# A change to a kernel

A Trainium2 kernel in raw Bass. Each change is traced through the code before it is run; then its result is given, and at the end why.

## The inputs

From the reference program:

~~~python
D_MODEL = 1024
BATCH = 1
SEQ = 1024
DEPTH = 2
DEC_BATCH = 8
DEC_SEQ = 4
PAST_LEN = 256
PAGE_SIZE = 128
N_A_LAYERS = DEPTH // 2
N_B_LAYERS = DEPTH - N_A_LAYERS
D_RNN = D_MODEL
N_RG_BLOCKS = 8
RG_BLOCK = D_RNN // N_RG_BLOCKS
RG_CONV_W = 4
RG_C = 8.0
HEAD_DIM = 64
N_HEADS = D_MODEL // (2 * HEAD_DIM)
D_K = N_HEADS * 2 * HEAD_DIM
D_V = N_HEADS * 2 * HEAD_DIM
ATTN_SCALE = HEAD_DIM ** -0.5
D_FF = 3 * D_MODEL
FFN_CONV_W = 3
N_BUCKETS = 32
MAX_DISTANCE = 128
Q_BLOCK = 128
EPS = 1e-6
NEG_INF = -1e30
kernel_name = 'yoco_rglru_diffattn_step'
~~~

The reference program's inputs, by name, type and shape:

~~~text
x_prompt: float32 [1, 1024, 1024]
x_sample: float32 [8, 4, 1024]
state_rglru_h: float32 [1, 8, 1024]
state_rglru_conv: float32 [1, 8, 3, 1024]
state_ffn_conv: float32 [2, 8, 2, 6144]
cache_k: float32 [20, 128, 8, 2, 64]
cache_v: float32 [20, 128, 8, 128]
page_table: int32 [8, 2]
rel_bias: float32 [32, 8]
norm_mix: float32 [2, 1024]
norm_ffn: float32 [2, 1024]
final_norm: float32 [1024]
rg_w_in: float32 [1, 1024, 2048]
rg_conv_w: float32 [1, 4, 1024]
rg_conv_b: float32 [1, 1024]
rg_w_a: float32 [1, 8, 128, 128]
rg_b_a: float32 [1, 1024]
rg_w_x: float32 [1, 8, 128, 128]
rg_b_x: float32 [1, 1024]
rg_lambda: float32 [1, 1024]
rg_w_out: float32 [1, 1024, 1024]
kv_norm: float32 [1024]
w_kv: float32 [1024, 2048]
attn_w_q: float32 [1, 1024, 1024]
lam_q1: float32 [1, 64]
lam_k1: float32 [1, 64]
lam_q2: float32 [1, 64]
lam_k2: float32 [1, 64]
attn_subln: float32 [1, 128]
attn_w_o: float32 [1, 1024, 1024]
ffn_w_up: float32 [2, 1024, 6144]
ffn_conv_w: float32 [2, 3, 6144]
ffn_conv_b: float32 [2, 6144]
ffn_w_down: float32 [2, 3072, 1024]
~~~

## The kernel

This version passes the check below. Parts that the changes do not touch are left out, as marked.

~~~python
from contextlib import ExitStack
import numpy as np
import concourse.bass as bass
from concourse import mybir
P = 128
D = 1024
KT = D // P
SEQ = 1024
NB, NS = 8, 4
TS = NB * NS
T = SEQ + TS
NCH = 3
CH = T // NCH
# ... lines 14 to 17 left out
NH = 8
# ... lines 19 to 32 left out
U_A = U_F0 + F_UNITS
U_O = U_A + 3 * NH
U_F1 = U_O + KT
NU = U_F1 + F_UNITS
A_RG = 0
A_OUT = A_RG + 4 * KT
A_F0 = A_OUT + KT
F_ACCS = 12 * GROUPS
A_A = A_F0 + F_ACCS
A_O = A_A + 2
A_F1 = A_O + KT
# ... lines 44 to 57 left out
def accs_after():
# ... lines 59 to 72 left out
    out += [A_O + o + 1 for o in range(KT)]
# ... lines 74 to 91 left out
SCOLS = TS + PAST
TILES = (0, 7, 1, 6, 2, 5, 3, 4)
STEPS = NH * 8
LEAD = 16
RATE = 9
PRODUCTS = (3 * NH - 2) * NCH * KT
# ... lines 98 to 101 left out
def filled(g):
    return min(LEAD + RATE * (g + 1), PRODUCTS)
def chunks_by(g, more):
    return min(LEAD + RATE * g + more, PRODUCTS) // KT
def ring_order():
    order = []
    for g in range(STEPS + 3):
        h, t = divmod(g, 8)
        if 2 <= g < STEPS + 2:
            order += [("w", g - 2, b) for b in range(halves(g - 2))]
        if g < STEPS and t == 2:
            order += [("v", h, 0), ("v", h, 1), ("v", h, 2)]
        if g < STEPS and t in (0, 2, 4):
            order.append((("scores", "weights", "output")[t // 2], h))
        if g < STEPS and t == 5:
            order.append(("turned", h))
        if g >= 3:
# ... lines 119 to 125 stand in the diff
def program(nc, I, O, S):
    F32, F32R, I32 = mybir.dt.float32, mybir.dt.float32r, mybir.dt.int32
    ALU, ACT = mybir.AluOpType, mybir.ActivationFunctionType
    X_AXIS = mybir.AxisListType.X
    with ExitStack() as ctx:
        top = [(nc.sbuf_base + 63) // 64 * 64]
        def at(name, shape, dt, offset):
# ... lines 133 to 139 left out
        X = sb("x", [P, KT, T])
# ... lines 141 to 143 left out
        XNH = sb("xn_hi", [P, KT, T], F32R)
        XNL = sb("xn_lo", [P, KT, T], F32R)
# ... lines 146 to 148 left out
        WHI = sb("w_hi", [P, 2, KT, P], F32R)
        WLO = sb("w_lo", [P, 2, KT, P], F32R)
# ... lines 151 to 153 left out
        IDENT = sb("ident", [P, P])
        EPSC = sb("eps", [P, 1])
        CARRY = sb("carriers", [P, 11])
# ... lines 157 to 162 left out
        SUBG = sb("subln_scaled", [P, 1])
# ... lines 164 to 186 left out
        TAB = at("bias_table", [BUCKETS + 1, NH], F32, a0 + 2048)
        HOT = at("one_hot", [BUCKETS + 1, LINE], F32, a0 + 4096)
        BLN = at("bias_line", [NH, LINE], F32, a0 + 4096 + 4 * LINE)
        HHI = at("h_hi", [P, 4, T], F32R, a0)
        HLO = at("h_lo", [P, 4, T], F32R, a0 + 16 * T)
# ... lines 192 to 209 left out
        V = [yr(f"v{p}", [P, KT, P]) for p in range(2)]
# ... lines 211 to 213 left out
        WTS = [zr(f"w_t{p}", [P, 512 + 512 * p]) for p in range(2)]
# ... lines 215 to 229 left out
        SOUT = fr("sample_out", [P, SBB, P])
# ... lines 231 to 237 left out
        PS = ctx.enter_context(nc.psum_tensor("psum", [P, 8, 512], F32))
        def sem(name):
            return ctx.enter_context(nc.semaphore(name))
        w_in = [sem("w_in0"), sem("w_in1")]
        w_hi, w_lo = sem("w_hi"), sem("w_lo")
        g_in = [sem("g_in0"), sem("g_in1")]
        g_hi, g_lo = sem("g_hi"), sem("g_lo")
        acc_done = sem("acc_done")
        acc_free = [sem("acc_free0"), sem("acc_free1")]
        sq_done, sum_done, sum_mm, root_done = (
            sem(n) for n in ("sq_done", "sum_done", "sum_mm", "root_done"))
        nhi_done, nlo_done, xn_free, yt_done = (
            sem(n) for n in ("nhi_done", "nlo_done", "xn_free", "yt_done"))
        x_in = [sem(f"x_in{k}") for k in range(KT)]
        c_in, lam_in, tab_in, rst_in, fst_in = (
            sem(n) for n in ("c_in", "lam_in", "tab_in", "rst_in", "fst_in"))
        pool_const, act_const, dve_const, scal_done = (
            sem(n) for n in ("pool_const", "act_const", "dve_const", "scal_done"))
        line_mm, line_read, row_out, line_out = (
            sem(n) for n in ("line_mm", "line_read", "row_out", "line_out"))
        rec_state, rec_tap, rec_used, xc_ready, xch_ready, xcl_ready, gel_ready, s_ready, sqrt_ready, h_done, y_done = (
            sem(n) for n in ("rec_state", "rec_tap", "rec_used", "xc_ready", "xch_ready", "xcl_ready",
                             "gel_ready", "s_ready", "sqrt_ready", "h_done", "y_done"))
        FS = [{n: sem(f"{n}{i}") for n in ("u_state", "u_used", "tap_done", "vc_ready", "gc_ready", "gg_ready",
                                           "hf_ready", "hh_ready", "hl_ready", "tail_out")}
              for i in range(2)]
        x_out, x_back = sem("x_out"), sem("x_back")
        w_gain = sem("w_gain")
        chunk_done, raw_done = sem("chunk_done"), sem("raw_done")
        qkh_done, qkl_done = sem("qkh_done"), sem("qkl_done")
        q_zero, qs_done, ks_done = sem("q_zero"), sem("qs_done"), sem("ks_done")
        kv_out = [sem("kv_out0"), sem("kv_out1")]
        ev_done, ev_free = sem("ev_done"), [sem("ev_free0"), sem("ev_free1")]
        bias_in = [sem("bias_in0"), sem("bias_in1")]
        s_done, ttr_done, e_done, wc_done = (
# ... lines 273 to 284 stand in the diff
        block = ctx.enter_context(nc.Block())
        def col(c, n=None):
            return COL[:, c:c + 1] if n is None else COL[:, bass.ds(n + c, 1)]
        XCS = (Z[0], XC1)
        def as_acc(line):
            return line.rearrange("p (c t) -> p c t", c=NCH)
        def acc(a):
            s = a % 2
            return PS[:, 3 * s:3 * s + 3, 0:CH]
# ... lines 294 to 302 left out
        def wait_acc(eng, a, i=None, m=0):
            eng.wait_ge(acc_done, val(a + 1, i, m))
# ... lines 305 to 309 left out
        def bank(e):
            return 6 + EV[e] % 2
        def wait_event(eng, *e):
            eng.wait_ge(ev_done, EV[e] + 1)
        def wait_event_read(eng, *e):
            eng.wait_ge(ev_free[EV[e] % 2], EV[e] // 2 + 1)
# ... lines 316 to 318 left out
        def wait_raw(eng, n):
            if n < 2:
                wait_read(eng, A_A + n)
            else:
                eng.wait_ge(raw_done, 3 * (n - 1))
# ... lines 324 to 333 left out
        def _(sp):
            def load_weights(s, u):
                sp.dma_start(WRAW[:, s], I["w"][bass.ds(u, 1)].rearrange("u p k f -> p (u k) f")
                             ).then_inc(w_in[s], 16)
            def pairs(lo, hi):
                for u in range(lo, hi):
                    sp.wait_ge(w_lo, u - 1)
                    load_weights(u % 2, u)
            def load_gates(n):
                if n >= 2:
                    sp.wait_ge(g_lo, n - 1)
                sp.dma_start(GRAW[:, n % 2], I["gates"][n]).then_inc(g_in[n % 2], 16)
            load_weights(0, 0)
            sp.dma_start(COL[:, :], I["columns"]).then_inc(c_in, 16)
# ... lines 348 to 356 left out
            def strip(h):
                line = S["line"][h:h + 1, P - 1:P - 1 + P * (LINE - 1)]
                sp.dma_start(BIAS[:, h % 2], line.rearrange("h (p m) -> p (h m)", m=LINE - 1)[:, 0:SEQ]
                             ).then_inc(bias_in[h % 2], 16)
            def sample_bias(h):
                for r in range(NS):
                    off = REL0 - PAST - r
                    sp.dma_start(SBI[r:P:NS, TS:SCOLS + NS],
                                 S["row"][h:h + 1, off:off + NKEY].to_broadcast([P // NS, NKEY])
                                 ).then_inc(sb_in, 16)
            def key_pages(h):
                for c in range(NB * NPG):
                    sp.dma_start(KC[:, c], I["cache_k"][bass.ds(page[c], 1), :, h:h + 1, :].rearrange(
                        "n d h s -> d (n h s)")).then_inc(kc_in, 16)
            def value_pages(h):
                for c in range(NB * NPG):
                    sp.dma_start(VC[:, c], I["cache_v"][bass.ds(page[c], 1), :, h:h + 1, :].rearrange(
                        "n s h e -> s (n h e)")).then_inc(vc_in, 16)
            pairs(U_A, U_A + 2)
            sp.wait_ge(line_out, 16)
# ... lines 377 to 379 left out
            sp.dma_start(PT[:, :], I["page_table"]).then_inc(pages_in, 16)
            sp.dma_start(SMK[:, :], I["sample_rows"]).then_inc(mask_in, 16)
            pairs(U_A + 2, U_A + 4)
            sp.wait_ge(pages_in, 16)
            page = [sp.value_load(PT[0:1, c:c + 1], min_val=0, max_val=NPOOL - 1)
                    for c in range(NB * NPG)]
            sp.wait_ge(x_out, 16)
# ... lines 387 to 389 left out
            for h in range(NH):
# ... lines 391 to 393 left out
                if h + 1 < NH:
                    wait_event(sp, "scores", h)
                    key_pages(h + 1)
                    wait_event_read(sp, "scores", h)
                    sample_bias(h + 1)
                if 3 * h + 7 < 3 * NH:
                    pairs(U_A + 3 * h + 7, U_A + 3 * h + 8)
                if h + 1 < NH:
                    wait_event(sp, "output", h)
                    value_pages(h + 1)
                if 0 < h < NH - 1:
                    sp.wait_ge(ttr_done, 16 * h)
# ... lines 406 to 419 stand in the diff
                sp.dma_start(O["y"][:, k, :], Y[:, k, :]).then_inc(y_out, 16)
            sp.wait_ge(y_out, 16 * KT)
            sp.wait_ge(rg_out, 32)
            for s in range(2):
                sp.wait_ge(kv_out[s], outs_by(3 * NH - 2 + s))
                sp.wait_ge(FS[s]["tail_out"], 16)
        @block.gpsimd
        def _(pool):
# ... lines 428 to 433 left out
            def split(u, used, i=None, m=0, stride=0):
                s = u % 2
                if used:
                    pool.wait_ge(acc_done, val(used, i, stride))
                pool.wait_ge(w_in[s], val(16 * (u // 2 + 1), i, 8 * m))
                pool.tensor_scalar(WHI[:, s], WRAW[:, s], 1.0, 0.0, ALU.mult, ALU.add
                                   ).then_inc(w_hi, 1)
                pool.wait_ge(w_hi, val(u + 1, i, m))
                pool.tensor_tensor(WLO[:, s], WRAW[:, s], WHI[:, s].bitcast(F32), ALU.subtract
                                   ).then_inc(w_lo, 1)
# ... lines 444 to 459 left out
            def gates(n):
                if n >= 2:
                    pool.wait_ge(acc_done, acc_diag(n - 2) + 2)
# ... lines 463 to 479 left out
            def split_scaled(n):
                u = U_A + n
                s = u % 2
                if n < 4:
                    pool.wait_ge(acc_done, AFTER[u - 2])
                else:
                    pool.wait_ge(chunk_done, 3 * (n - 3))
# ... lines 487 to 492 left out
                pool.tensor_scalar(WHI[:, s], WRAW[:, s], 1.0, 0.0, ALU.mult, ALU.add
                                   ).then_inc(w_hi, 1)
                pool.wait_ge(w_hi, u + 1)
                pool.tensor_tensor(WLO[:, s], WRAW[:, s], WHI[:, s].bitcast(F32), ALU.subtract
                                   ).then_inc(w_lo, 1)
# ... lines 498 to 515 left out
            for j in range(2):
                pool.wait_ge(chunk_done, 3 * (3 * NH + j - 3))
                split(U_O + j, 0)
            turns(U_O + 2, 2, KT // 2 - 1)
            ffn(U_F1)
        @block.tensor
        def _(pe):
            def product(s, k, a, hi, lo, start, stop, whi=WHI, wlo=WLO):
                for w, r, first, final in ((whi, hi, True, False), (wlo, hi, False, False),
                                           (whi, lo, False, True)):
                    for c in range(NCH):
                        last = pe.matmul(PS[:, 3 * (a % 2) + c, 0:CH], w[:, s, k, :],
                                         r[:, c * CH:(c + 1) * CH],
                                         start=start and first, stop=stop and final)
                return last
            def unit(u, a, i=None, m=0, stride=0, lows=None, release=False):
                pe.wait_ge(w_lo, val(u + 1, i, m))
                wait_room(pe, a, i, stride)
                for k in range(KT):
                    if lows is not None:
                        pe.wait_ge(nlo_done, lows + k + 1)
                    last = product(u % 2, k, a, XNH[:, k, :], XNL[:, k, :], k == 0, k == KT - 1)
                    if release and k < KT - 1:
                        last.then_inc(xn_free, 1)
                last.then_inc(acc_done, 1)
# ... lines 541 to 549 left out
            def bias_line():
                pe.wait_ge(tab_in, 32)
                pe.wait_ge(dve_const, 1)
                for c in range(2):
                    last = pe.matmul(PS[0:NH, 6 + c, :], TAB[:, :], HOT[:, c * 512:(c + 1) * 512],
                                     start=True, stop=True)
                last.then_inc(line_mm, 1)
                pe.wait_ge(line_read, 1)
            def diag(n):
                pe.wait_ge(g_lo, n + 1)
                pe.wait_ge(xcl_ready, n + 1)
                for g in range(2):
                    a = acc_diag(n) + g
                    wait_room(pe, a)
                    product(n % 2, g, a, XCH[:, :], XCL[:, :], True, True, GHI, GLO
                            ).then_inc(acc_done, 1)
            pe.wait_ge(pool_const, 4)
            for k in range(KT):
                pe.wait_ge(nlo_done, k + 1)
                for j in range(2):
                    if k == 0:
                        pe.wait_ge(w_lo, j + 1)
                    last = product(j, k, acc_rec(j), XNH[:, k, :], XNL[:, k, :], k == 0, k == KT - 1)
                    if k == KT - 1:
                        last.then_inc(acc_done, 1)
# ... lines 575 to 584 left out
            for k in range(KT):
                pe.wait_ge(nlo_done, KT + k + 1)
                for j in range(2):
                    if k == 0:
                        pe.wait_ge(w_lo, U_OUT + j + 1)
                        wait_room(pe, A_OUT + j)
                    last = product(j, k, A_OUT + j, XNH[:, k, :], XNL[:, k, :], k == 0, k == KT - 1)
                    if k == KT - 1:
                        last.then_inc(acc_done, 1)
# ... lines 594 to 598 left out
            def ffn(l, u0, a0, lows, norm):
# ... lines 600 to 604 left out
                def down(u, a, g, i=None):
                    pe.wait_ge(FS[l]["hl_ready"], val(2 * g + 2, i, 4))
                    for o in range(KT):
                        s = (u + o // 4) % 2
                        if o % 4 == 0:
                            pe.wait_ge(w_lo, val(u + o // 4 + 1, i, 12))
                        wait_room(pe, a + o, i, 24)
                        for t in range(2):
                            h = 2 * (g % 2) + t
                            last = product(s, 2 * (o % 4) + t, a + o, HHI[:, h, :], HLO[:, h, :],
                                           t == 0, t == 1)
                        last.then_inc(acc_done, 1)
# ... lines 617 to 631 left out
            def fill(n):
                for j in range(pos[0], min(pos[0] + n, PRODUCTS)):
                    q, k = divmod(j, KT)
                    m, c = divmod(q, NCH)
                    if j == 0:
                        wait_read(pe, A_A)
                    if q >= 2 and k == 0:
                        pe.wait_ge(raw_done, q - 1)
                    if c == 0 and k == 0:
                        pe.wait_ge(w_lo, U_A + 2 + m + 1)
                    s, cols = (U_A + m) % 2, slice(c * CH, (c + 1) * CH)
                    pe.matmul(PS[:, q % 2, 0:CH], WHI[:, s, k, :], XNH[:, k, cols],
                              start=(k == 0), stop=False)
                    pe.matmul(PS[:, q % 2, 0:CH], WLO[:, s, k, :], XNH[:, k, cols],
                              start=False, stop=False)
                    last = pe.matmul(PS[:, q % 2, 0:CH], WHI[:, s, k, :], XNL[:, k, cols],
                                     start=False, stop=(k == KT - 1))
                    if k == KT - 1:
                        last.then_inc(chunk_done, 1)
                pos[0] = min(pos[0] + n, PRODUCTS)
            def open_event(*e):
                if EV[e] >= 2:
                    pe.wait_ge(ev_free[EV[e] % 2], EV[e] // 2)
                return bank(e)
            def scores(g):
# ... lines 657 to 661 left out
                if g:
                    pe.wait_ge(ttr_done, 2 * g)
                for b in range(0, n, 512):
                    w = min(512, n - b)
                    for j, (q, k) in enumerate(((QHI, KHI), (QLO, KHI), (QHI, KLO))):
                        for c in range(2):
                            rows = slice(c * HD, (c + 1) * HD)
                            last = pe.matmul(PS[:, 2 + 2 * c + b // 512, 0:w],
                                             q[p][rows, i * P:(i + 1) * P], k[p][rows, b:b + w],
                                             start=(j == 0), stop=(j == 2))
                            if j == 2 and b + w == n:
                                last.then_inc(s_done, 1)
            def turn_weights(g):
                pe.wait_ge(wc_done, g + 1)
                for half in range(halves(g)):
                    z = open_event("w", g, half)
                    for b in range(4 * half, min(4 * half + 4, tile_of(g) + 1)):
                        last = pe.transpose(PS[:, z, (b % 4) * P:(b % 4 + 1) * P],
                                            PR0[g % 4][:, b * P:(b + 1) * P], IDENT[:, :])
                    last.then_inc(ev_done, 1)
            def values(g):
                i, p = tile_of(g), g // 8 % 2
                wait_weights_read(pe, g)
                if g % 8 == 0:
                    wait_event_read(pe, "v", g // 8, 1)
                z = open_event("o", g)
                for b in range(i + 1):
                    last = pe.matmul(PS[:, z, 0:P], WTS[g % 2][:, b * P:(b + 1) * P], V[p][:, b, :],
                                     start=(b == 0), stop=(b == i))
                last.then_inc(ev_done, 1)
            def turn_values(h):
                n = 3 * h + 2
                wait_raw(pe, n)
                for half in range(2):
                    z = open_event("v", h, half)
                    for b in range(4):
                        j = 4 * half + b
                        last = pe.transpose(PS[:, z, b * P:(b + 1) * P],
                                            RAW[n % 2][:, j * P:(j + 1) * P], IDENT[:, :])
                    last.then_inc(ev_done, 1)
                z = open_event("v", h, 2)
                pe.transpose(PS[0:TS, z, 0:P], RAW[n % 2][:, SEQ:T], IDENT[:, :]).then_inc(ev_done, 1)
            def sample_scores(h):
# ... lines 705 to 713 left out
                for bb in range(SBB):
                    for j in range(SG):
                        b = SG * bb + j
                        last = pe.matmul(PS[32 * j:32 * (j + 1), z, TS:SCOLS],
# ... lines 718 to 720 left out
                last.then_inc(ev_done, 1)
            def sample_weights(h):
# ... lines 723 to 725 left out
                for g in range(NPG):
                    last = pe.transpose(PS[:, z, (g + 1) * P:(g + 2) * P],
                                        SPR[:, TS + g * P:TS + (g + 1) * P], IDENT[:, :])
                last.then_inc(ev_done, 1)
            def sample_output(h):
# ... lines 731 to 733 left out
                z = open_event("output", h)
                for bb in range(SBB):
                    for g in range(NPG + 1):
                        for j in range(SG):
                            w = SW[:, g, :] if g < NPG else SWN[:, :]
                            v = VC[:, NPG * (SG * bb + j) + g, :] if g < NPG else VS[:, :]
                            last = pe.matmul(PS[32 * j:32 * (j + 1), z, P * bb:P * (bb + 1)], w, v,
                                             start=(g == 0), stop=(g == NPG))
                last.then_inc(ev_done, 1)
            def sample_turn(h):
                wait_event_read(pe, "output", h)
                z = open_event("turned", h)
                for bb in range(SBB):
                    last = pe.transpose(PS[:, z, P * bb:P * (bb + 1)], SOUT[:, bb, :], IDENT[:, :])
                last.then_inc(ev_done, 1)
            def turn_output(h, half):
                pe.wait_ge(on_done, h + 1)
                z = open_event("ot", h, half)
                for b in range(4):
# ... lines 753 to 767 stand in the diff
                scores(g)
                fill(RATE // 3)
                if g >= 2:
                    turn_weights(g - 2)
                if t == 2:
                    turn_values(h)
                fill(RATE // 3)
# ... lines 775 to 777 left out
                    sample_weights(h)
                if t == 4:
                    sample_output(h)
                if t == 5:
                    sample_turn(h)
                if g >= 3:
                    values(g - 3)
# ... lines 785 to 808 stand in the diff
            wait_event_read(pe, "ot", NH - 1, 1)
            ffn(1, U_F1, A_F1, 5 * KT, 3)
            wait_read(pe, A_F1 + F_ACCS - 1)
            norm_sum(4)
        @block.scalar
        def _(act):
            step = Steps(act, act_step)
            def square(r, k):
                if k >= 2:
                    act.wait_ge(sum_done, KT * r + k - 1)
                act.activation(Z[k % 2][:, 0:T], X[:, k, :], ACT.Square).then_inc(sq_done, 1)
            def high(gain, k):
                act.activation(XNH[:, k, :], X[:, k, :], ACT.Copy, scale=col(gain + k)
                               ).then_inc(nhi_done, 1)
            def root(r):
                act.wait_ge(sum_mm, 2 * r + 1)
                act.activation(RINV[:, 0:SEQ].rearrange("p (b t) -> p b t", b=2), PS[:, 6:8, :],
                               ACT.Sqrt, bias=EPSC[:, :], scale=1.0 / D).then_inc(root_done, 1)
                act.wait_ge(sum_mm, 2 * r + 2)
                act.activation(RINV[:, SEQ:T], PS[:, 6, 0:TS], ACT.Sqrt, bias=EPSC[:, :],
                               scale=1.0 / D).then_inc(root_done, 1)
# ... lines 830 to 841 left out
            for k in range(KT):
                act.dma_start(X[:, k, :], I["x"][:, k, :]).then_inc(x_in[k], 16)
# ... lines 844 to 849 left out
            def bias_line():
                act.wait_ge(line_mm, 1)
                act.activation(BLN[:, 0:SEQ].rearrange("h (c n) -> h c n", c=2), PS[0:NH, 6:8, :],
                               ACT.Copy, scale=-1.0).then_inc(line_read, 1)
                act.wait_ge(line_read, 1)
                act.wait_ge(dve_const, 3)
                act.dma_start(S["row"], BLN[:, :]).then_inc(row_out, 16)
# ... lines 857 to 863 left out
            act.activation(SPT[:, 1], SPT[:, 0], ACT.Exp, scale=-1.0).then_inc(act_const, 1)
# ... lines 865 to 870 left out
            def tap(n):
                act.wait_ge(rec_used, n + 1)
                act.activation(samples(Z[4], RW - 1)[:, :, 0:RW - 1], RST[:, n], ACT.Copy
# ... lines 874 to 877 left out
                act.activation(Z[6][:, 0:m], Z[4][:, 0:m], ACT.Identity, scale=col(C_RGW + n),
                               bias=col(C_RGB + n)).then_inc(rec_tap, 1)
            def xc_high(n):
# ... lines 881 to 883 left out
                act.activation(XCH[:, :], XCS[n % 2][:, 0:T], ACT.Copy).then_inc(xch_ready, 1)
# ... lines 885 to 888 left out
            def recurrence(n):
# ... lines 890 to 892 left out
                act.activation(as_acc(Z[6][:, 0:T]), acc(acc_diag(n)), ACT.Tanh, scale=0.5,
# ... lines 894 to 896 left out
                act.activation(as_acc(Z[1][:, 0:T]), acc(acc_diag(n) + 1), ACT.Tanh, scale=0.5,
                               bias=HBX[:, n:n + 1]).then_inc(acc_free[(acc_diag(n) + 1) % 2], 1)
                wait_read(act, acc_diag(n))
                act.activation(Z[2][:, 0:T], Z[6][:, 0:T], ACT.Tanh, scale=SP2[:, n:n + 1],
                               bias=SP2[:, n:n + 1]).then_inc(s_ready, 1)
                act.activation(Z[3][:, 0:T], Z[6][:, 0:T], ACT.Exp, scale=SPM[:, n:n + 1],
# ... lines 903 to 905 left out
            def y_high(k):
                act.wait_ge(y_done, k + 1)
                act.wait_ge(xn_free, k + 1) if k < KT - 1 else wait_acc(act, acc_gate(KT - 1))
                act.activation(XNH[:, k, :], Y[:, k, :], ACT.Copy).then_inc(nhi_done, 1)
# ... lines 910 to 926 left out
            act.dma_start(S["line"].rearrange("h (p i) -> p h i", p=P),
                          S["row"].unsqueeze(0).to_broadcast([P, NH, LINE])).then_inc(line_out, 16)
            act.dma_start(O["rg_conv"], RTAIL[:, :, :, :]).then_inc(rg_out, 16)
            act.dma_start(O["rg_h"], HTAIL[:, :, :]).then_inc(rg_out, 16)
            def ffn(l, a0):
                q = FS[l]
                TMP = (Z[6], Z[3])
                def up(g, i=None):
                    for t in range(2):
                        f = 2 * g + t
                        for v in range(2):
# ... lines 938 to 943 left out
                            act.activation(samples(Z[4 + v], FW - 1)[:, :, 0:FW - 1], src, ACT.Copy
# ... lines 945 to 954 left out
                            act.activation(TMP[v][:, 0:m], Z[4 + v][:, 0:m], ACT.Identity,
                                           scale=w0, bias=wb).then_inc(q["tap_done"], 1)
# ... lines 957 to 962 left out
                        act.activation(HHI[:, f % 4, :], Z[2][:, 0:T], ACT.Copy
# ... lines 964 to 975 left out
            for k in range(KT):
                wait_read(act, down_acc(A_F0, GROUPS - 1, k))
                act.activation(XNH[:, k, :], X[:, k, :], ACT.Copy).then_inc(nhi_done, 1)
# ... lines 979 to 981 left out
            act.dma_start(S["x"], X[:, :, :]).then_inc(x_out, 16)
            def high_qk(n):
                h, k = divmod(n, 3)
                wait_raw(act, n)
                if h >= 2:
                    act.wait_ge(s_done, 16 * (h - 1))
                elif h == 0:
                    act.wait_ge(x_out, 16)
                act.activation((QHI, KHI)[k][h % 2][:, :], RAW[n % 2][:, 0:SEQ], ACT.Copy
                               ).then_inc(qkh_done, 1)
            def sample_queries(h):
# ... lines 993 to 996 left out
                for c in range(2):
                    q = slice(c * HD, (c + 1) * HD)
                    for bb in range(SBB):
                        o = bb * (P + NS) + 8 * c
                        new = RAW[3 * h % 2][q, SEQ + bb * SG * NS:SEQ + (bb + 1) * SG * NS]
                        last = act.activation(
                            QP[q, o:o + P].rearrange("p (j y) -> p j y", j=SG)[:, :, 0:NS],
                            new.rearrange("p (j s) -> p j s", j=SG), ACT.Copy)
                last.then_inc(qs_done, 1)
            def keys_out(h):
# ... lines 1007 to 1010 left out
                act.activation(KS[:, :], RAW[n % 2][:, SEQ:T], ACT.Copy).then_inc(ks_done, 1)
            def values_out(h):
# ... lines 1013 to 1015 left out
                for half in range(2):
                    wait_event(act, "v", h, half)
                    act.activation(V[h % 2][:, 4 * half:4 * half + 4, :].rearrange("p t e -> p (t e)"),
                                   PS[:, bank(("v", h, half)), :], ACT.Copy
                                   ).then_inc(ev_free[EV["v", h, half] % 2], 1)
                wait_event(act, "v", h, 2)
                if h:
                    wait_event(act, "output", h - 1)
                act.activation(VS[0:TS, :], PS[0:TS, bank(("v", h, 2)), 0:P], ACT.Copy
                               ).then_inc(ev_free[EV["v", h, 2] % 2], 1)
            def weights_back(g):
# ... lines 1027 to 1029 left out
                for half in range(halves(g)):
                    e = ("w", g, half)
                    wait_event(act, *e)
                    lo, hi = 512 * half, min(n, 512 * half + 512)
                    act.activation(WTS[g % 2][:, lo:hi], PS[:, bank(e), 0:hi - lo], ACT.Copy
                                   ).then_inc(ev_free[EV[e] % 2], 1)
            def exponentials(g):
                h, i = g // 8, tile_of(g)
                for c in range(2):
                    act.wait_ge(ttr_done, 2 * g + c + 1)
                    pr = PR[c][g % (4 - 2 * c)][:, 0:(i + 1) * P]
                    act.activation(pr, pr, ACT.Exp, scale=-1.0, bias=MX[:, g % 4, c:c + 1],
# ... lines 1042 to 1049 left out
            def deviation(h):
                act.wait_ge(var_done, h + 1)
                act.activation(SM[:, 2], SM[:, 1], ACT.Sqrt, scale=1.0 / P).then_inc(std_done, 1)
            def output_back(h, half):
                e = ("ot", h, half)
                if h and half == 0:
                    act.wait_ge(o_out, 16 * h)
                wait_event(act, *e)
                act.activation(OTB[:, 512 * half:512 * (half + 1)], PS[:, bank(e), :], ACT.Copy,
                               scale=SUBG[:, :]).then_inc(ev_free[EV[e] % 2], 1)
                if half == 1:
# ... lines 1061 to 1066 stand in the diff
                               accum_out=SST[:, 1:2]).then_inc(sexp_done, 1)
            def sample_second(h):
                e = ("weights", h)
                wait_event(act, *e)
                if h:
                    act.wait_ge(sw_done, 2 * h)
                for g in range(NPG + 1):
                    rows = TS if g == 0 else P
                    out = SCN[:, :] if g == 0 else SC1[:, g - 1, :]
                    act.activation(out.rearrange("p (j r) -> p j r", j=SG),
                                   PS[0:rows, bank(e), g * P:(g + 1) * P].rearrange(
                                       "p (j r) -> p j r", j=SG)[:, :, 8:16], ACT.Copy
                                   ).then_inc(sc1_done, 1)
            def sample_back(h):
                e = ("output", h)
# ... lines 1082 to 1084 left out
                act.activation(SOUT[:, :, :].rearrange("p b e -> p (b e)"), PS[:, bank(e), 0:SBB * P],
                               ACT.Copy).then_inc(ev_free[EV[e] % 2], 1)
            def high_o(h):
                act.wait_ge(o_back[h], 16)
                act.activation(XNH[:, h, 0:SEQ], XNL[:, h, 0:SEQ].bitcast(F32), ACT.Copy
                               ).then_inc(nhi_done, 1)
            high_qk(0)
            sample_queries(0)
            high_qk(1)
# ... lines 1094 to 1100 stand in the diff
                if t == 3:
                    sample_second(h)
                if t == 5:
                    sample_back(h)
                if g >= 2:
                    weights_back(g - 2)
                if t == 2:
                    values_out(h)
                exponentials(g)
# ... lines 1110 to 1116 left out
                    high_qk(3 * h + 3)
                    sample_queries(h + 1)
                if t == 6 and h + 1 < NH:
                    high_qk(3 * h + 4)
                    keys_out(h + 1)
                if g >= STEPS - 6:
                    high_o(g - (STEPS - 6))
# ... lines 1124 to 1130 stand in the diff
            act.activation(OSQ[:, :, :].rearrange("p h t -> p (h t)"),
                           PS[:, bank(("squares",)), 0:NH * TS], ACT.Sqrt,
                           scale=1.0 / P, bias=EPSC[:, :]).then_inc(ev_free[EV["squares",] % 2], 1)
            weights_back(STEPS - 1)
# ... lines 1135 to 1149 stand in the diff
            ffn(1, A_F1)
            for k in range(KT):
                wait_read(act, down_acc(A_F1, GROUPS - 1, k))
                square(4, k)
            root(4)
        @block.vector
        def _(dve):
            step = Steps(dve, dve_step)
            MUL, ADD, SUB = ALU.mult, ALU.add, ALU.subtract
# ... lines 1159 to 1172 left out
            def evac_line(a, line, hist, i=None, m=0):
                wait_acc(dve, a, i, m)
                b = 3 * (a % 2)
                c2, left = 2 * CH, SEQ - 2 * CH
                dve.tensor_tensor(line[:, hist:hist + c2].rearrange("p (c t) -> p c t", c=2),
                                  PS[:, b:b + 2, 0:CH],
# ... lines 1179 to 1181 left out
                dve.tensor_tensor(samples(line, hist)[:, :, hist:hist + NS],
                                  PS[:, b + 2, left:CH].rearrange("p (b s) -> p b s", b=NB),
# ... lines 1184 to 1197 left out
            def low(m, gain, k):
                dve.wait_ge(nhi_done, KT * m + k + 1)
                dve.scalar_tensor_tensor(XNL[:, k, :], X[:, k, :], col(gain + k),
                                         XNH[:, k, :].bitcast(F32), MUL, SUB).then_inc(nlo_done, 1)
# ... lines 1202 to 1204 left out
            def low_plain(done, k):
                dve.wait_ge(nhi_done, done + k + 1)
                dve.tensor_tensor(XNL[:, k, :], X[:, k, :], XNH[:, k, :].bitcast(F32), SUB
                                  ).then_inc(nlo_done, 1)
            def add_to_x(a, k, i=None, m=0, tm=0):
                wait_acc(dve, a, i, m)
                x = X[:, k, :] if not tm else tile(X, k, i, tm)
# ... lines 1212 to 1215 left out
            dve.memset(CARRY[:, 0:1], 1.0).then_inc(dve_const, 1)
# ... lines 1217 to 1227 left out
            dve.tensor_scalar(SUBG[:, :], col(C_SUB), 1.0 - LAM_INIT, None, MUL)
# ... lines 1229 to 1242 left out
            step(dve.tensor_tensor(NLAM[:, 2:3], NLAM[:, 1:2], NLAM[:, 0:1], SUB))
            step(dve.tensor_scalar(NLAM[:, 3:4], NLAM[:, 2:3], LAM_INIT, None, SUB))
# ... lines 1245 to 1258 left out
            def xc_low(n):
                dve.wait_ge(xch_ready, n + 1)
                dve.tensor_tensor(XCL[:, :], XCS[n % 2][:, 0:T], XCH[:, :].bitcast(F32), SUB
# ... lines 1262 to 1291 left out
            def y_low(k):
                dve.wait_ge(nhi_done, KT + k + 1)
                dve.tensor_tensor(XNL[:, k, :], Y[:, k, :], XNH[:, k, :].bitcast(F32), SUB
                                  ).then_inc(nlo_done, 1)
# ... lines 1296 to 1332 left out
            def ffn(l, a0):
# ... lines 1334 to 1372 left out
                def low_h(f, i):
                    dve.wait_ge(q["hh_ready"], val(f + 1, i, 4))
                    dve.wait_ge(q["hf_ready"], val(f + 1, i, 4))
                    dve.tensor_tensor(HLO[:, f % 4, :], Z[2][:, 0:T], HHI[:, f % 4, :].bitcast(F32),
                                      SUB).then_inc(q["hl_ready"], 1)
# ... lines 1378 to 1439 left out
            def evac_chunks(upto):
                for q in range(taken[0], upto):
                    m, c = divmod(q, NCH)
                    n = m + 2
                    cols = slice(c * CH, (c + 1) * CH)
                    if c == 0:
                        line_free(n)
                    dve.wait_ge(chunk_done, q + 1)
                    if n % 3 == 0:
                        dve.scalar_tensor_tensor(RAW[n % 2][:, cols], PS[:, q % 2, 0:CH], -HD ** -0.5,
                                                 RINV[:, cols], MUL, MUL).then_inc(raw_done, 1)
                    else:
                        dve.tensor_tensor(RAW[n % 2][:, cols], PS[:, q % 2, 0:CH], RINV[:, cols], MUL
                                          ).then_inc(raw_done, 1)
                taken[0] = max(taken[0], upto)
            def output_rows(g):
                h, i = g // 8, tile_of(g)
                wait_event(dve, "o", g)
                if g >= 16 and g % 8 == 0:
                    wait_event(dve, "ot", h - 2, 1)
                e = EV["o", g]
                dve.tensor_copy(OQ[:, h % 2, i, :], PS[:, 6 + e % 2, 0:P]).then_inc(ev_free[e % 2], 1)
            def biased(g):
# ... lines 1463 to 1470 left out
                for c in range(2):
                    dve.wait_ge(s_done, 2 * g + c + 1)
                    dve.memset(CARRY[:, 1 + c:2 + c], 0.0)
                    dve.tensor_tensor_reduce(
# ... lines 1475 to 1477 left out
                        MX[:, g % 4, c:c + 1]).then_inc(ttr_done, 1)
# ... lines 1479 to 1509 left out
            def sample_biased(h):
                e = EV["scores", h]
# ... lines 1512 to 1515 left out
                dve.memset(CARRY[:, 3:4], 0.0)
                dve.tensor_tensor_reduce(SPR[:, :], PS[:, 6 + e % 2, 0:SCOLS], SBI[:, 0:SCOLS],
                                         1.0, 3e38, ADD, ALU.min, SST[:, 0:1]
                                         ).then_inc(ev_free[e % 2], 1)
# ... lines 1520 to 1524 left out
            def sample_combined(h):
                e = EV["weights", h]
                z = 6 + e % 2
                dve.wait_ge(sc1_done, 3 * h + 3)
                if h:
                    wait_event(dve, "output", h - 1)
# ... lines 1531 to 1542 left out
                dve.memset(CARRY[:, 4:5], 0.0).then_inc(ev_free[e % 2], 1)
            def sample_rows(h):
                e = EV["turned", h]
                wait_event(dve, "turned", h)
                for bb in range(SBB):
                    o = bb * (P + NS)
                    last = dve.tensor_copy(
                        OSM[:, h, bb * SG * NS:(bb + 1) * SG * NS].rearrange("p (j s) -> p j s", j=SG),
                        PS[:, 6 + e % 2, o:o + SG * 40].rearrange("p (j x) -> p j x", j=SG)[:, :, 0:NS])
                last.then_inc(ev_free[e % 2], 1)
            def low_o(h):
# ... lines 1554 to 1559 stand in the diff
                    output_rows(g - 4)
                if t == 1:
                    sample_biased(h)
                if t == 3:
                    sample_combined(h)
                if t == 6:
                    sample_rows(h)
                biased(g)
                evac_chunks(chunks_by(g, RATE // 3))
                if g:
# ... lines 1570 to 1573 left out
                    sample_normalized(h)
                if h and t == 4:
                    variance(h - 1)
                if h and t == 5:
                    scaled(h - 1)
                if g == STEPS - 2:
                    wait_event_read(dve, "turned", NH - 1)
                    dve.memset(CARRY[:, 5:6], 0.0).then_inc(osm_done, 1)
# ... lines 1582 to 1587 stand in the diff
            wait_event_read(dve, "squares")
            step(dve.reciprocal(OSQ[:, :, :], OSQ[:, :, :]))
            dve.tensor_tensor(OSM[:, :, :], OSM[:, :, :], OSQ[:, :, :], MUL).then_inc(son_done, 1)
# ... lines 1591 to 1611 stand in the diff
            for k in range(KT):
                add_to_x(down_acc(A_F1, GROUPS - 1, k), k)
                add_square(4, k)
            inverse(4)
            for k in range(KT):
                dve.scalar_tensor_tensor(Y[:, k, :], X[:, k, :], col(C_GOUT + k), RINV[:, :],
                                         MUL, MUL).then_inc(yt_done, 1)
_OUTPUTS = {
# ... lines 1620 to 1655 left out
def kernel(x_prompt, x_sample, state_rglru_h, state_rglru_conv, state_ffn_conv, cache_k, cache_v,
# ... lines 1657 to 1674 left out
    def cols(*vectors):
        return np.concatenate([_tiles(v) for v in vectors], 1)
    columns = cols(
# ... lines 1678 to 1705 left out
    S = {k: nc.dram_tensor(f"scratch_{k}", s, dt.float32, kind="Internal").ap()
         for k, s in {"x": (P, KT, T), "row": (NH, LINE), "line": (NH, P * LINE),
                       "o": (P, NH, SEQ)}.items()}
    program(nc, I, O, S)
# ... lines 1710 to 1723 left out
~~~

## The check

Each version is built for the chip and then run in the instruction-level simulator with its race detector on. The run must end, and the outputs must be finite and agree with the reference within bounds. A version can fail by a data race, a semaphore race, a deadlock, NaN or inf, wrong values, a read of memory that it has not written, or a refusal by the build. The simulator fills memory that was never written with NaN and refuses most reads of bytes that still belong to an earlier tile.

## Change 1, to the kernel above

~~~diff
--- before.py
+++ after.py
@@ -119,7 +119,7 @@
             order.append(("o", g - 3))
         if g < STEPS and h and t >= 6:
             order.append(("ot", h - 1, t - 6))
-        if g == STEPS:
+        if g == STEPS - 1:
             order.append(("squares",))
     return order + [("ot", NH - 1, 0), ("ot", NH - 1, 1)]
 EV = {e: n for n, e in enumerate(ring_order())}
@@ -273,12 +273,12 @@
             sem(n) for n in ("s_done", "ttr_done", "e_done", "wc_done"))
         osq_done, var_done, std_done, on_done = (
             sem(n) for n in ("osq_done", "var_done", "std_done", "on_done"))
-        o_out, o_back = sem("o_out"), [sem(f"o_back{h}") for h in range(NH - 1)]
+        o_out, o_back = sem("o_out"), [sem(f"o_back{h}") for h in range(NH - 2)]
         pages_in, kc_in, vc_in, sb_in = (sem(n) for n in ("pages_in", "kc_in", "vc_in", "sb_in"))
         mask_in, sb_ready, sexp_done, spn_done, sc1_done, sw_done = (
             sem(n) for n in ("mask_in", "sb_ready", "sexp_done", "spn_done", "sc1_done", "sw_done"))
-        osm_done, sosq_done, sostd_done, son_done, osh_done, osl_done = (
-            sem(n) for n in ("osm_done", "sosq_done", "sostd_done", "son_done", "osh_done", "osl_done"))
+        osm_done, sosq_done, son_done, osh_done, osl_done, oth_done = (
+            sem(n) for n in ("osm_done", "sosq_done", "son_done", "osh_done", "osl_done", "oth_done"))
         rg_out = sem("rg_out")
         y_out = sem("y_out")
         dve_step, act_step = sem("dve_step"), sem("act_step")
@@ -406,14 +406,13 @@
                     strip(h + 1)
             pairs(U_O, U_O + 2)
             sp.wait_ge(chunk_done, PRODUCTS // KT)
-            for h in range(NH - 1):
+            for h in range(NH - 2):
                 sp.wait_ge(o_out, 16 * (h + 1))
                 sp.dma_start(XNL[:, h, 0:SEQ].bitcast(F32), S["o"][:, h, :]).then_inc(o_back[h], 16)
-                if h == NH - 3:
-                    wait_event(sp, "output", NH - 1)
-                    sp.wait_ge(s_done, 16 * (NH - 1))
-                    sp.wait_ge(x_out, 16)
-                    sp.dma_start(X[:, :, :], S["x"]).then_inc(x_back, 16)
+            wait_event(sp, "output", NH - 1)
+            sp.wait_ge(s_done, 16 * (NH - 1))
+            sp.wait_ge(x_out, 16)
+            sp.dma_start(X[:, :, :], S["x"]).then_inc(x_back, 16)
             pairs(U_O + 2, NU)
             for k in range(KT):
                 sp.wait_ge(yt_done, k + 1)
@@ -753,15 +752,21 @@
                     last = pe.transpose(PS[:, z, b * P:(b + 1) * P], OQ[:, h % 2, 4 * half + b, :],
                                         IDENT[:, :])
                 last.then_inc(ev_done, 1)
-            def project(ks):
-                for k in ks:
-                    pe.wait_ge(nlo_done, 4 * KT + k + 1)
-                    for j in range(2):
-                        if k == 0:
-                            pe.wait_ge(w_lo, U_O + j + 1)
-                        last = product(j, k, A_O + j, XNH[:, k, :], XNL[:, k, :], k == 0, k == KT - 1)
-                        if k == KT - 1:
-                            last.then_inc(acc_done, 1)
+            def project(k, j, chunks):
+                pe.wait_ge(nlo_done, 4 * KT + k + 1)
+                if k == 0:
+                    pe.wait_ge(w_lo, U_O + j + 1)
+                for c in chunks:
+                    cols = slice(c * CH, (c + 1) * CH)
+                    z = 3 * j + c
+                    pe.matmul(PS[:, z, 0:CH], WHI[:, j, k, :], XNH[:, k, cols],
+                              start=(k == 0), stop=False)
+                    pe.matmul(PS[:, z, 0:CH], WLO[:, j, k, :], XNH[:, k, cols],
+                              start=False, stop=False)
+                    last = pe.matmul(PS[:, z, 0:CH], WHI[:, j, k, :], XNL[:, k, cols],
+                                     start=False, stop=(k == KT - 1))
+                if k == KT - 1:
+                    last.then_inc(acc_done, 1)
             fill(LEAD)
             for g in range(STEPS):
                 h, t = divmod(g, 8)
@@ -785,24 +790,34 @@
                 fill(RATE - 2 * (RATE // 3))
                 if h and t >= 6:
                     turn_output(h - 1, t - 6)
-            turn_weights(STEPS - 2)
-            values(STEPS - 3)
+                if g == STEPS - 5:
+                    pe.wait_ge(raw_done, PRODUCTS // KT)
+                if g >= STEPS - 5:
+                    project(g - (STEPS - 5), 0, (0, 1))
             pe.wait_ge(sosq_done, 1)
             z = open_event("squares")
             pe.matmul(PS[:, z, 0:NH * TS], ONES[:, :], OSQ[:, :, :].rearrange("p h t -> p (h t)"),
                       start=True, stop=True).then_inc(ev_done, 1)
+            project(5, 0, (0, 1))
+            pe.wait_ge(ttr_done, 2 * STEPS)
+            turn_weights(STEPS - 2)
+            values(STEPS - 3)
+            for k in range(3):
+                project(k, 1, (0, 1))
             turn_weights(STEPS - 1)
-            pe.wait_ge(raw_done, PRODUCTS // KT)
-            pe.wait_ge(ttr_done, 2 * STEPS)
+            values(STEPS - 2)
+            for k in range(3, 6):
+                project(k, 1, (0, 1))
+            values(STEPS - 1)
             pe.wait_ge(osl_done, 1)
-            project(range(0, 2))
-            values(STEPS - 2)
-            project(range(2, 4))
-            values(STEPS - 1)
-            project(range(4, NH - 1))
+            for k in range(6):
+                for j in range(2):
+                    project(k, j, (2,))
             turn_output(NH - 1, 0)
             turn_output(NH - 1, 1)
-            project((NH - 1,))
+            for k in range(6, NH):
+                for j in range(2):
+                    project(k, j, range(NCH))
             for s in range(2, KT):
                 unit(U_O + s, A_O + s, release=(s == KT - 1))
             wait_event_read(pe, "ot", NH - 1, 0)
@@ -1061,6 +1076,11 @@
                     wait_event_read(act, "ot", h, 0)
                     wait_event_read(act, "ot", h, 1)
                     act.dma_start(S["o"][:, h, :], OTB[:, :]).then_inc(o_out, 16)
+            def output_high(h, half):
+                e = ("ot", h, half)
+                wait_event(act, *e)
+                act.activation(XNH[:, h, 512 * half:512 * (half + 1)], PS[:, bank(e), :], ACT.Copy,
+                               scale=SUBG[:, :]).then_inc(nhi_done if half else oth_done, 1)
             def sample_exponentials(h):
                 wait_event_read(act, "scores", h)
                 act.activation(SPR[:, :], SPR[:, :], ACT.Exp, scale=-1.0, bias=SST[:, 0:1],
@@ -1094,7 +1114,7 @@
             keys_out(0)
             for g in range(STEPS):
                 h, t = divmod(g, 8)
-                if h and t == 7:
+                if 0 < h < NH - 1 and t == 7:
                     output_back(h - 1, 0)
                 if h > 1 and t == 0:
                     output_back(h - 2, 1)
@@ -1124,7 +1144,9 @@
                 if g == STEPS - 2:
                     act.wait_ge(osm_done, 1)
                     act.activation(OSQ[:, :, :], OSM[:, :, :], ACT.Square).then_inc(sosq_done, 1)
-            output_back(NH - 2, 1)
+            act.wait_ge(chunk_done, PRODUCTS // KT)
+            for half in range(2):
+                output_high(NH - 2, half)
             weights_back(STEPS - 2)
             square_sum(STEPS - 4)
             wait_event(act, "squares")
@@ -1135,15 +1157,11 @@
             act.wait_ge(son_done, 1)
             act.activation(XNH[:, :, SEQ:T], OSM[:, :, :], ACT.Copy, scale=SUBG[:, :]
                            ).then_inc(osh_done, 1)
-            high_o(NH - 2)
             for g in range(STEPS - 3, STEPS):
                 square_sum(g)
             deviation(NH - 1)
             for half in range(2):
-                e = ("ot", NH - 1, half)
-                wait_event(act, *e)
-                act.activation(XNH[:, NH - 1, 512 * half:512 * (half + 1)], PS[:, bank(e), :], ACT.Copy,
-                               scale=SUBG[:, :]).then_inc(nhi_done if half else osh_done, 1)
+                output_high(NH - 1, half)
             act.dma_start(FST[:, :, :, :], I["ffn_state"][1]).then_inc(fst_in, 16)
             norm_after_units(3, A_O, C_GFFN1, KT - 1)
             act.wait_ge(fst_in, 32)
@@ -1554,6 +1572,17 @@
                 dve.wait_ge(nhi_done, 4 * KT + h + 1)
                 dve.tensor_tensor(XNL[:, h, 0:SEQ], XNL[:, h, 0:SEQ].bitcast(F32),
                                   XNH[:, h, 0:SEQ].bitcast(F32), SUB).then_inc(nlo_done, 1)
+            def output_low(h, half):
+                e = EV["ot", h, half]
+                cols = slice(512 * half, 512 * (half + 1))
+                dve.wait_ge(*((nhi_done, 4 * KT + h + 1) if half else (oth_done, h - NH + 3)))
+                dve.scalar_tensor_tensor(XNL[:, h, cols], PS[:, 6 + e % 2, :], SUBG[:, :],
+                                         XNH[:, h, cols].bitcast(F32), MUL, SUB
+                                         ).then_inc(ev_free[e % 2], 1)
+                if half:
+                    wait_event_read(dve, "ot", h, 0)
+                    wait_event_read(dve, "ot", h, 1)
+                    dve.memset(CARRY[:, 6 + h - (NH - 2):7 + h - (NH - 2)], 0.0).then_inc(nlo_done, 1)
             for g in range(STEPS):
                 h, t = divmod(g, 8)
                 if g >= 4:
@@ -1582,6 +1611,8 @@
                 evac_chunks(chunks_by(g, 2 * (RATE // 3)))
                 if g >= STEPS - 6:
                     low_o(g - (STEPS - 6))
+            for half in range(2):
+                output_low(NH - 2, half)
             output_rows(STEPS - 4)
             combine(STEPS - 1)
             output_rows(STEPS - 3)
@@ -1591,21 +1622,12 @@
             dve.wait_ge(osh_done, 1)
             dve.scalar_tensor_tensor(XNL[:, :, SEQ:T], OSM[:, :, :], SUBG[:, :],
                                      XNH[:, :, SEQ:T].bitcast(F32), MUL, SUB).then_inc(osl_done, 1)
-            low_o(NH - 2)
             output_rows(STEPS - 2)
             output_rows(STEPS - 1)
             variance(NH - 1)
             scaled(NH - 1)
             for half in range(2):
-                e = EV["ot", NH - 1, half]
-                cols = slice(512 * half, 512 * (half + 1))
-                dve.wait_ge(*((nhi_done, 4 * KT + NH) if half else (osh_done, 2)))
-                dve.scalar_tensor_tensor(XNL[:, NH - 1, cols], PS[:, 6 + e % 2, :], SUBG[:, :],
-                                         XNH[:, NH - 1, cols].bitcast(F32), MUL, SUB
-                                         ).then_inc(ev_free[e % 2], 1)
-            dve.wait_ge(ev_free[EV["ot", NH - 1, 0] % 2], EV["ot", NH - 1, 0] // 2 + 1)
-            dve.wait_ge(ev_free[EV["ot", NH - 1, 1] % 2], EV["ot", NH - 1, 1] // 2 + 1)
-            dve.memset(CARRY[:, 6:7], 0.0).then_inc(nlo_done, 1)
+                output_low(NH - 1, half)
             dve.wait_ge(x_back, 16)
             norm_after_units(3, A_O, 5, C_GFFN1)
             ffn(1, A_F1)
~~~

### Trace

1. Hunks in order.
 - `ring_order`: `squares` moves from g = 64 to g = 63, which changes the `EV` numbers.
 - Semaphores: `o_back` shrinks from 7 to 6, `sostd_done` goes, `oth_done` comes.
 - SP: reload of `S["o"]` for h 0..5 only; the X reload moves after the loop.
 - PE `project(k, j, chunks)`: banks 3j+c, split by chunk.
 - PE tail: projection starts inside the loop at g = 59; squares, weights and values are re-interleaved.
 - ACT `output_high`: new, reads the `ot` bank, writes XNH, increments `oth_done` or `nhi_done`.
 - ACT loop: `output_back(h - 1, 0)` at t = 7 is now skipped for h = 7.
 - ACT tail: `output_high(6, *)` replaces `output_back(6, 1)` and `high_o(6)`; `output_high(7, *)` replaces the inline code.
 - DVE `output_low`: new, reads the `ot` bank, writes XNL, releases `ev_free`; called for heads 6 and 7 after the loop.

2. Ring order against PE issue order. For g = 63 (h = 7, t = 7) the list gets w61 halves, o60, ot(6,1), squares; then g = 64 gives w62, o61; g = 65 gives w63, o62; g = 66 gives o63; then ot(7,0), ot(7,1). PE issues turn_weights(61), values(60), turn_output(6,1), squares, turn_weights(62), values(61), turn_weights(63), values(62), values(63), turn_output(7,*). The orders agree, so bank numbering is consistent.

3. Banks of `project`. With j = 0 and chunks (0, 1) it uses banks 0 and 1, which `fill` also uses as `q % 2`. PRODUCTS is 22·3·8 = 528, and `filled(56)` is min(16+9·57, 528) = 528, so filling is over before g = 59. The line `pe.wait_ge(raw_done, PRODUCTS // KT)` at g = 59 (66 chunks) closes the evacuation. Banks 3 and 4 for j = 1 belong to scores, whose last read is covered by `pe.wait_ge(ttr_done, 2 * STEPS)`. Chunk 2 (banks 2 and 5) comes later still. In each bank the start flag is set only at k = 0, and the chunks live in separate banks, so no group clears another's bits, by the zero-region rule of the Trainium skill's page "PSUM — Partial Sum Buffer".

4. Small items. `CARRY` has 11 columns; `output_low` uses column 6 for head 6 and column 7 for head 7. `oth_done` is awaited at h − NH + 3, which is 1 for h = 6 and 2 for h = 7, matching the two increments by half 0. `scalar_tensor_tensor` has one PSUM tensor input, with XNH and the pointer scalar in SBUF, which is legal for the Vector engine. `o_out` reaches 16·6 from output_back of heads 0..5: `output_back(5, 0)` runs at h = 6, t = 7 and `output_back(5, 1)`, which issues head 5's DMA, at h = 7, t = 0. `o_back[0..5]` suits `high_o(0..5)`.

5. Release of ot(6,0). Which instruction frees its bank now? Previously, `output_back(6, 0)` ran at the head of ACT's g = 63 iteration, with `.then_inc(ev_free[EV[e] % 2], 1)`. The new condition `if 0 < h < NH - 1 and t == 7` is false for h = 7. `output_high` increments only `oth_done` or `nhi_done`. So the only release left is DVE's `output_low(6, 0)`, after the DVE loop, and it waits for `oth_done >= 1`. That comes from ACT's `output_high(6, 0)`, placed after ACT's loop, following `act.wait_ge(chunk_done, PRODUCTS // KT)`.

6. Who needs that bank next? Let ot(6,0) have index n. At g = 62 it is the last entry appended. At g = 63 the first entries are ("w", 61, 0) = n+1 and ("w", 61, 1) = n+2, provided tile 61 has two halves. 61 % 8 = 5 and TILES[5] = 5; the body of `tile_of` is left out, but `WTS` has 512 + 512·p columns with p = g % 2, which fits odd steps holding the tiles 7, 6, 5, 4. Tile 5 has 6 blocks, and `turn_weights` handles four per half, so two halves exist.

7. Is n+2 held until n is released? `open_event` does `pe.wait_ge(ev_free[EV[e] % 2], EV[e] // 2)`. For index n+2 there are exactly (n+2)//2 earlier events of the same parity, n among them. Each gives one increment, and later ones of that parity have not opened. The wait therefore needs the release of ot(6,0). PE stands in turn_weights(61), half 1, in iteration g = 63.

8. Can ACT reach `output_high` while PE stands there? ACT's iteration g = 63 runs `if g >= 2: weights_back(g - 2)`, that is weights_back(61). It loops over both halves and calls `wait_event(act, *e)`, which needs `ev_done >= n+3` for half 1. PE gives that increment only after the transposes into n+2. ACT is thus stuck in the loop, ahead of `output_high(6, 0)`. The Trainium skill's page "PSUM — Partial Sum Buffer" calls the ScalarE and VectorE queues strict FIFO, so nothing later on ACT can overtake that wait.

9. Could DVE break the circle? Its release of n follows its own wait on `oth_done`, whose sole source is ACT's `output_high`. Even if DVE's g = 63 iteration ended, it would stop there. The circle is: PE open_event(w, 61, 1) → DVE output_low(6, 0) → ACT output_high(6, 0) → ACT weights_back(61) → PE.

10. Does an earlier head meet the same thing? At h = 6, t = 7 the condition holds, `output_back(5, 0)` runs before `weights_back(53)`, and n is released in time. Heads 1 to 6 pass; only the last head fails. The SP change is separate: it waits for o_out 96, which is met by then, and plays no part.

11. Weighing. Banks, `CARRY` indices and the event order close. The removed release of ot(6,0) at the head of g = 63 leaves a four-link wait that no timing avoids, and no earlier fault appears in the printed lines. The forecast is a hang near the end of the attention loop. The remaining doubt is the unseen `tile_of` body.

Verdict before the run: it deadlocks (chance of passing: 4 in 100).

### Result

The version deadlocked.

~~~text
DeadlockException: Deadlock detected!
simulate(): machine quiescent with 17 timeline(s) still parked — deadlock:
  Core 0: PE waits for ACT, ACT waits for PE.
  Core 0: PE is stuck at I-14118 (Matmult, kernel.py:678): ev_free1 (Sem185) is 109 and must be >= 110. ACT I-21953 (Activation, kernel.py:1049) would add 1, but ACT is stuck at it; 6 more instructions would add to it.
  Core 0: ACT is stuck at I-21953 (Activation, kernel.py:1049): ev_done (Sem183) is 221 and must be >= 222. PE I-14119 (Matmult, kernel.py:678) would add 1, but comes 1 instr
~~~

## Trying a fix

Steps 5 to 9 found this circle: PE's `ev_free1` wait for 110 opens event 221, ("w", 61, 1), and ACT's `ev_done` wait for 222 is that event. Event 219, ot(6,0), needs its ACT and DVE reads inside iteration 63, ahead of `weights_back(61)`.

~~~diff
--- before.py
+++ after.py
@@ -1117,4 +1117,7 @@
                 if 0 < h < NH - 1 and t == 7:
                     output_back(h - 1, 0)
+                if g == STEPS - 1:
+                    act.wait_ge(chunk_done, PRODUCTS // KT)
+                    output_high(NH - 2, 0)
                 if h > 1 and t == 0:
                     output_back(h - 2, 1)
@@ -1145,7 +1148,5 @@
                     act.wait_ge(osm_done, 1)
                     act.activation(OSQ[:, :, :], OSM[:, :, :], ACT.Square).then_inc(sosq_done, 1)
-            act.wait_ge(chunk_done, PRODUCTS // KT)
-            for half in range(2):
-                output_high(NH - 2, half)
+            output_high(NH - 2, 1)
             weights_back(STEPS - 2)
             square_sum(STEPS - 4)
@@ -1588,4 +1589,6 @@
                 if g >= 4:
                     output_rows(g - 4)
+                if g == STEPS - 1:
+                    output_low(NH - 2, 0)
                 if t == 1:
                     sample_biased(h)
@@ -1612,6 +1615,5 @@
                 if g >= STEPS - 6:
                     low_o(g - (STEPS - 6))
-            for half in range(2):
-                output_low(NH - 2, half)
+            output_low(NH - 2, 1)
             output_rows(STEPS - 4)
             combine(STEPS - 1)
~~~

Event 219 is filled at the end of PE's iteration 62, so both reads can finish before event 221 opens. Event 223 may stay after the loops, since its successor 225 opens there too. Filling ends at g = 56, so the early `chunk_done` wait is met and row 6 is free. The order of `nhi_done` and `nlo_done` is unchanged. The tail's event order closes when traced; the risk is a race or wait in left-out lines that the hang hid. Chance of passing: 82 in 100.

The patched version passed the check.

The patched version passed the check and was not run on a chip. The patch cures the fault and keeps the direct write of head 6. It gives up the freedom to leave half 0 until after the loops: in iteration 63 DVE now waits for ACT's read. By the printed lines, the DVE call could stand anywhere in iteration 63 ahead of `low_o(5)`, which needs ACT past `weights_back(61)`.

## Why change 1 failed

The deciding rule comes from the code: a ring slot reopens only after its previous event's release, and each engine meets its waits in program order. Before the change, `output_back(6, 0)` at the head of g = 63 released the slot before `weights_back(61)`. A chip (not run) would hang too: the Trainium skill's page "PSUM — Partial Sum Buffer" gives ScalarE and VectorE queues as strict FIFO.

The trace in hindsight. The forecast was right, and by the reported cause. Steps 5 to 9 decided it, and they hold. Step 6 rested on the left-out bodies of `halves` and `tile_of`; the message's counts bear out two halves for step 61, which settles the doubt kept in step 11. The message names only PE and ACT; the DVE link of step 9 follows from the code. The patched version passed once both reads of ot(6,0) stood inside iteration 63, and no second fault showed.

To carry over. When a change moves the release of a ring slot to another engine or to a later point, find the event two places later in the ring and check that no engine on the release path must first wait for that event, directly or through another engine's wait.
